# A change to a kernel

A Trainium2 kernel in Tile. Each change is traced through the code before it is run; then its result is given, and at the end why.

## The inputs

From the reference program:

~~~python
D_MODEL = 1024
BATCH = 1
SEQ = 512
DEPTH = 2
N_MIXERS = 2
CHUNK = 64
A_HEADS = 8
A_DK = 128
A_DV = 128
A_CONV = 5
A_W = A_HEADS * A_DK
A_VW = A_HEADS * A_DV
A_CONV_CH = 2 * A_W + A_VW
A_IN = 2 * A_W + 2 * A_VW + 4 * A_HEADS
B_HEADS = 4
B_DK = 128
B_DV = 256
B_RANK = 16
B_TAU = 16.0
B_KW = B_HEADS * B_DK
B_VW = B_HEADS * B_DV
B_IN = 2 * B_KW + 2 * B_VW + 2 * B_RANK
D_FF = 4 * D_MODEL
DEEPNORM_ALPHA = (2 * DEPTH) ** 0.25
DEEPNORM_BETA = (8 * DEPTH) ** -0.25
LN_EPS = 1e-5
RMS_EPS = 1e-6
N_A_LAYERS = (DEPTH + 1) // 2
N_B_LAYERS = DEPTH // 2
kernel_name = "hybrid_gdn_gla_deepnorm_encoder"
F32 = jnp.float32
_drawn_inputs = setup_inputs
def setup_inputs(seed: int = 0) -> dict:
    key = jax.random.key(seed)
    ks = jax.random.split(key, 20)
    nrm = jax.random.normal
    x = nrm(ks[0], (BATCH, SEQ, D_MODEL), F32)
    a_w_in = nrm(ks[1], (N_A_LAYERS, D_MODEL, A_IN), F32) * D_MODEL ** -0.5
    a_conv = nrm(ks[2], (N_A_LAYERS, A_CONV, A_CONV_CH), F32) * A_CONV ** -0.5
    a_alog = jnp.log(jax.random.uniform(ks[3], (N_A_LAYERS, 2, A_HEADS), F32, 1.0, 16.0))
    dt = jnp.exp(jax.random.uniform(ks[4], (N_A_LAYERS, 2, A_HEADS), F32, math.log(1e-3), math.log(1e-1)))
    a_dt_bias = dt + jnp.log(-jnp.expm1(-dt))
    a_norm_g = 1.0 + 0.02 * nrm(ks[5], (N_A_LAYERS, A_DV), F32)
    a_w_out = nrm(ks[6], (N_A_LAYERS, A_VW, D_MODEL), F32) * (A_VW ** -0.5 * DEEPNORM_BETA)
    b_w_in = nrm(ks[7], (N_B_LAYERS, D_MODEL, B_IN), F32) * D_MODEL ** -0.5
    b_gate_w2 = nrm(ks[8], (N_B_LAYERS, 2, B_RANK, B_KW), F32) * B_RANK ** -0.5
    b_gate_b = 0.1 * nrm(ks[9], (N_B_LAYERS, 2, B_KW), F32)
    b_norm_g = 1.0 + 0.02 * nrm(ks[10], (N_B_LAYERS, B_DV), F32)
    b_w_out = nrm(ks[11], (N_B_LAYERS, B_VW, D_MODEL), F32) * (B_VW ** -0.5 * DEEPNORM_BETA)
    ln1_g = 1.0 + 0.02 * nrm(ks[12], (DEPTH, D_MODEL), F32)
    ln1_b = 0.02 * nrm(ks[13], (DEPTH, D_MODEL), F32)
    mlp_w1 = nrm(ks[14], (DEPTH, D_MODEL, D_FF), F32) * D_MODEL ** -0.5
    mlp_w2 = nrm(ks[15], (DEPTH, D_FF, D_MODEL), F32) * (D_FF ** -0.5 * DEEPNORM_BETA)
    ln2_g = 1.0 + 0.02 * nrm(ks[16], (DEPTH, D_MODEL), F32)
    ln2_b = 0.02 * nrm(ks[17], (DEPTH, D_MODEL), F32)
    return {"x": x, "a_w_in": a_w_in, "a_conv": a_conv, "a_alog": a_alog, "a_dt_bias": a_dt_bias,
            "a_norm_g": a_norm_g, "a_w_out": a_w_out, "b_w_in": b_w_in, "b_gate_w2": b_gate_w2,
            "b_gate_b": b_gate_b, "b_norm_g": b_norm_g, "b_w_out": b_w_out, "ln1_g": ln1_g,
            "ln1_b": ln1_b, "mlp_w1": mlp_w1, "mlp_w2": mlp_w2, "ln2_g": ln2_g, "ln2_b": ln2_b}
def setup_inputs(seed=0):
    import zlib
    import numpy as np
    out = dict(_drawn_inputs(seed))
    spreads = {}
    factors = {'a_norm_g': 8.0, 'b_gate_b': 6.308, 'b_norm_g': 8.0}
    for name, (base, spread) in spreads.items():
        noise = np.random.default_rng([zlib.crc32(name.encode()), seed]).standard_normal(out[name].shape)
        drawn = base * np.exp(spread * noise) if base else spread * noise
        out[name] = __import__('jax').numpy.asarray(drawn.astype(out[name].dtype))
    for name, factor in factors.items():
        out[name] = (out[name] * factor).astype(out[name].dtype)
    return out
~~~

## The kernel

This version passes the check below. Parts that the changes do not touch are left out, as marked.

~~~python
import contextlib
import math
import numpy as np
import concourse.bass as bass
from concourse import mybir
from concourse.masks import make_identity
F32 = mybir.dt.float32
F32R = mybir.dt.float32r
BF16 = mybir.dt.bfloat16
F16 = mybir.dt.float16
AF = mybir.ActivationFunctionType
ALU = mybir.AluOpType
AX = mybir.AxisListType
PSUM = bass.MemoryType.PSUM
P = 128
S = 512
D = 1024
KT = D // P
NT = S // P
# ... lines 20 to 23 left out
class Ctx:
    def __init__(self, tc, nc, pools):
        self.tc, self.nc = tc, nc
        self.const, self.big, self.wst, self.whl, self.small = pools
        nc_ = nc
        self.ident = self.const.tile([P, P], F32, name="ident")
        make_identity(nc_, self.ident[:, :])
        self.xth = self.xtl = self.xt = None
        self.cols = None
        self.dma_i = 0
        nc.scalar.preload_act_table_set("natural_log_exp_and_others")
    def dma(self, out, in_):
        self.dma_i += 1
        eng = self.nc.sync
        eng.dma_start(out, in_)
    def exp_ln_after(self, ins):
        with self.tc.issue_after(ins.ins):
            self.nc.scalar.preload_act_table_set("natural_log_exp_and_others")
# ... lines 42 to 47 left out
    def in_order(self, engine):
        traced = self.nc.cur_bb.bb.instructions
        last = traced[-1]
        yield
        start = next(k for k in reversed(range(len(traced))) if traced[k] is last) + 1
        prev = None
        for i in list(traced[start:]):
            if i.engine == engine:
                if prev is not None:
# ... lines 57 to 61 left out
    def banks(self, **bufs):
        with contextlib.ExitStack() as es:
            self.psum = {tag: es.enter_context(self.tc.tile_pool(name="ps" + tag, bufs=n, space=PSUM))
                         for tag, n in bufs.items()}
            yield
    def bank(self, shape, dt, name, tag):
        return self.psum[tag].tile(list(shape), dt, name=name, tag=tag)
    def split(self, src, shape, pool=None):
        nc = self.nc
        if pool is None:
            hi = self.whl.tile(shape, F32R, name="wh", tag="wh")
            lo = self.whl.tile(shape, F32R, name="wl", tag="wl")
        else:
            pool, hi, lo, bufs = pool
            hi = pool.tile(shape, F32R, name=hi, tag=hi, bufs=bufs)
            lo = pool.tile(shape, F32R, name=lo, tag=lo, bufs=bufs)
# ... lines 78 to 87 stand in the diff
        return self.split(st, [P, 2, 512], pool)
    def mm3(self, ps, ah, al, bh, bl, start, stop, stick=False, **kw):
        mm = self.nc.tensor.matmul
        mm(ps, ah, bh, start=start, stop=False, **kw)
        with self.tc.high_priority() if stick else contextlib.nullcontext():
            mm(ps, ah, bl, start=False, stop=False, **kw)
            mm(ps, al, bh, start=False, stop=stop, **kw)
    def stack(self, src, times):
        nc = self.nc
        n = src.shape[-1]
        both = self.whl.tile([P, KT, n * (times + 1)], F32R, name="ws", tag="wh")
        hi = both[:, :, :n * times]
        if times > 1:
            nc.scalar.copy(hi.rearrange("p k (i n) -> p k i n", n=n), src.unsqueeze(2).to_broadcast([P, KT, times, n]))
        else:
            nc.scalar.copy(hi, src)
        self.low = nc.vector.tensor_tensor(both[:, :, n * times:], src, both[:, :, :n].bitcast(F32), ALU.subtract)
        return both, n * times
    def stacked(self, ps, w, n, xh, xl, start, stop):
        mm = self.nc.tensor.matmul
        mm(ps[:w.shape[-1]], w, xh, start=start, stop=stop, skip_group_check=True)
        mm(ps[:n], w[:, :n], xl, start=False, stop=stop, skip_group_check=True)
    def proj_cm(self, w, c0, tag, n=P, name="pj", parts=None):
        wh, wl = parts or self.wcols(w, c0, n)
        ps = self.bank([P, S], F32, name=name, tag=tag)
        for k in range(KT):
            self.mm3(ps[:n, :], wh[:, k, :], wl[:, k, :], self.xth[:, k, :], self.xtl[:, k, :],
                     k == 0, k == KT - 1)
        return ps
    def proj_halves(self, specs, between=None):
        between = between or {}
        out = [self.bank([P, S], F32, name=name, tag=tag) for _, name, tag in specs]
        for hf in range(2):
            sl = slice(hf * 256, hf * 256 + 256)
# ... lines 122 to 131 left out
    def new_x(self):
        self.xth = self.big.tile([P, KT, S], F32R, name="xth", tag="xth")
        self.xtl = self.big.tile([P, KT, S], F32R, name="xtl", tag="xtl")
    def xpose(self, t, src, tags=("tp",), qs=(0, 1), warm=None):
        nc = self.nc
        for q in qs:
# ... lines 138 to 143 left out
            hi = self.xth[:, 4 * q:4 * q + 4, t * P:(t + 1) * P]
            lo = self.xtl[:, 4 * q:4 * q + 4, t * P:(t + 1) * P]
            if self.cols is not None:
                cols, room = self.cols
# ... lines 148 to 152 left out
            last = nc.scalar.copy(hi, ps)
            nc.vector.tensor_tensor(lo, ps, hi.bitcast(F32), ALU.subtract)
        return last
    def xposes(self, t, *tags):
        src = self.xt[t]
# ... lines 158 to 162 left out
    def whiten(self, xs):
        nc = self.nc
        st = self.small.tile([P, 2, 6], F32, name="bst", tag="bst1", bufs=3)
# ... lines 166 to 196 left out
    def load_ln(self, g, b, tile, after=None):
        out = []
        for i in range(4):
            t = tile(i)
            src = (g, b)[i // 2]
# ... lines 202 to 206 left out
    def layernorm(self, z, out, par, last=False, split=1):
        nc = self.nc
        w = 512 // split
        st = self.small.tile([P, 2 * split, 6], F32, name="bst", tag=f"bst{split}", bufs=(4, 3, 2)[split])
        mv = self.small.tile([P, 2], F32, name="bmv", tag="bmv")
        rstd = self.small.tile([P, 1], F32, name="rstd", tag="rstd")
        for i in range(2 * split):
            nc.vector.bn_stats(st[:, i, :], z[i // split][:, i % split * w:i % split * w + w])
        nc.vector.bn_aggr(mv, st)
        self.rsqrt(rstd, mv[:, 1:2], 1, 1.0, LN_EPS)
        for q in range(2):
            nc.vector.scalar_tensor_tensor(out[q], z[q], mv[:, 0:1], par[q], ALU.subtract, ALU.mult)
        for q in range(2):
            if last or q == 0:
                nc.vector.scalar_tensor_tensor(out[q], out[q], rstd[:, 0:1], par[2 + q], ALU.mult, ALU.add)
            else:
                nc.scalar.mul(out[q], out[q], rstd[:, 0:1])
# ... lines 224 to 228 left out
    def out_part(self, w, ks, lhs, z, tag, hf):
        nc = self.nc
        ws = [self.wrows(w, k * P, hf * 512) for k in ks[::2]]
        for t in range(NT):
            ps = self.bank([P, 512], F32, name="oa", tag=tag)
            sl = slice(t * P, (t + 1) * P)
            for i, k in enumerate(ks):
                ah, al = lhs(k, sl)
                wh, wl = ws[i // 2]
                self.mm3(ps, ah, al, wh[:, i % 2, :], wl[:, i % 2, :], i == 0, i == len(ks) - 1)
            nc.vector.scalar_tensor_tensor(z[t][hf], z[t][hf], ALPHA, ps, ALU.mult, ALU.add)
    def out_pieces(self, w, ks, lhs, z, tag, halves=(0, 1), piece=2):
# ... lines 241 to 247 stand in the diff
                    wh, wl = ws[i // 2]
                    self.mm3(ps, ah, al, wh[:, i % 2, :], wl[:, i % 2, :], i == 0, i == len(ks) - 1)
                    if i == len(ks) - 1:
                        self.nc.vector.scalar_tensor_tensor(z[t][hf], z[t][hf], ALPHA, ps, ALU.mult, ALU.add)
                    if i % piece == piece - 1:
                        yield 0.68 * piece, 0.0
    def out_last(self, w, ks, lhs, z, tags, par, homes=None, xtags=("tp",), late=0, room=None):
        nc = self.nc
        homes = iter(homes or [None] * len(ks))
        ws = [[self.wrows(w, k * P, hf * 512, next(homes)) for k in ks[::2]] for hf in range(2)]
        banks = {}
        self.cols = room and (par, room)
        def part(t, hf, js):
            sl = slice(t * P, (t + 1) * P)
            if (t, hf) not in banks:
                banks[t, hf] = self.bank([P, 512], F32, name="ob", tag=tags[(2 * t + hf) % len(tags)])
                if not room:
                    nc.tensor.matmul(banks[t, hf], self.ident, z[t][hf], start=True, stop=False)
            for i in js:
                ah, al = lhs(ks[i], sl)
                wh, wl = ws[hf][i // 2]
                self.mm3(banks[t, hf], ah, al, wh[:, i % 2, :], wl[:, i % 2, :], room is not None and i == 0, i == len(ks) - 1)
        n, m = len(ks), len(ks) // 2
        with self.in_order(mybir.EngineType.PE) if late else contextlib.nullcontext():
            if late:
                for t in range(2):
                    for hf in range(2):
                        part(t, hf, range(m))
            for t in range(NT):
                for hf in range(2):
                    part(t, hf, range(m if late and t < 2 else 0, n))
                    if hf == 0 and 0 < late <= t:
                        self.xpose(t - late, self.xt[t - late], xtags)
                    if room:
                        nc.vector.tensor_tensor(self.xh(t)[hf], z[t][hf], banks[t, hf], ALU.add)
                if room:
                    self.whiten(self.xh(t))
                else:
                    self.layernorm([banks[t, hf] for hf in range(2)], self.xh(t), par, last=late and t == NT - 1)
                if not late:
                    self.xpose(t, self.xt[t], xtags)
        return [t for t in range(NT - late, NT)]
def mlp(c, w1, w2, g, b, left, before=None, out=None):
    tc, nc = c.tc, c.nc
    V, A, T = nc.vector, nc.scalar, nc.tensor
    G = 4
    GF = FF // G // P
    HF = GF // 2
    HT = S // 2
    with c.banks(pj=2, X=2, Y=2, Z=2), tc.tile_pool(name="mlp", bufs=2) as pool:
# ... lines 298 to 309 left out
        def raw():
            return pool.tile([P, 2, 512], F32, name="w2r", tag="w2r", bufs=8)
        def load(gi, i, j, after=None):
            for q in range(2):
                load_part(gi, i, j, q, after)
        def load_part(gi, i, j, q, after=None):
# ... lines 316 to 324 left out
        def t_pair(i):
            return tuple(pool.tile([P, HF, HT], F32R, name=f"t{2 * i + j}", tag=f"t{2 * i + j}", bufs=1) for j in range(2))
        def x_block(i, j):
            return tuple(t[:, HF * j:HF * j + HF, HT * i:HT * i + HT] for t in (c.xth, c.xtl))
        def combos():
            f = lambda t: t.bitcast(F32)
            tmp = pool.tile([P, 2, HF, HT], F32, name="tx", tag="h", bufs=3)
            u, v = tmp[:, 0], tmp[:, 1]
            a12, a21, a22 = x_block(0, 1), x_block(1, 0), x_block(1, 1)
            op = {1: x_block(0, 0), 2: a12, 4: a22}
            def pair_of(i, src, dst):
                A.copy(dst[0], src)
                V.tensor_tensor(dst[1], src, f(dst[0]), ALU.subtract)
                op[i] = dst
            def diff(out, a, b):
                V.tensor_tensor(out, f(a[0]), f(b[0]), ALU.subtract)
                V.tensor_tensor(out, out, f(a[1]), ALU.add)
                V.tensor_tensor(out, out, f(b[1]), ALU.subtract)
            def neg(out, a, b):
                V.scalar_tensor_tensor(out, a, -1.0, f(b[0]), ALU.mult, ALU.subtract)
                V.tensor_tensor(out, out, f(b[1]), ALU.subtract)
            diff(v, a22, a21)
            yield op
            pair_of(5, v, t_pair(0))
            yield op
            diff(u, op[1], a21)
            yield op
            neg(v, u, a22)
            yield op
            pair_of(6, v, t_pair(1))
            yield op
            if before:
                for t in range(NT):
                    c.affine(t, lnp)
                    yield op
            neg(v, v, a12)
            yield op
            pair_of(3, v, t_pair(2))
            yield op
            while not_done:
                yield op
            pair_of(7, u, a21)
        def urgent():
            return tc.high_priority()
        def pairs(op, hs):
            raws, ws = {}, {}
# ... lines 371 to 374 left out
                    raws[n, i] = t = c.wst.tile([P, KT, P], F32, name="wst", tag="wst")
# ... lines 376 to 396 left out
            def bank():
                return c.bank([P, S], F32, name="pq", tag="pj")[:, :HT]
# ... lines 399 to 404 left out
            for n in range(N):
# ... lines 406 to 414 left out
                Z = bank()
# ... lines 416 to 447 left out
        def pair(src, where="ah"):
            return c.split(src, [P, HF, HT], pool=ring(where))
        def add(t, hf, ps, op=ALU.add, cs=slice(0, 512)):
# ... lines 451 to 477 left out
        def seconds(hs, tail):
# ... lines 479 to 489 left out
            def banks(tag):
                return [c.bank([P, 512], F32, name="p" + tag, tag=tag) for _ in range(2)]
# ... lines 492 to 503 left out
            for m, (gi, i) in enumerate(seq):
# ... lines 505 to 507 left out
                Z = None if m == 0 else Z
                if m == 1:
                    Z = banks("Z")
# ... lines 511 to 538 left out
        def last(gi, hs):
# ... lines 540 to 577 left out
            def part(ps, t, hf, ks, cs=slice(0, 512)):
                sl = slice(t % 2 * P, t % 2 * P + P)
                for k in ks:
                    wh, wl = ws[4 * hf + k // 2]
                    ah, al = a[t // 2, k // HF]
                    c.mm3(ps[:, cs], ah[:, k % HF, sl], al[:, k % HF, sl], wh[:, k % 2, cs], wl[:, k % 2, cs],
                          k == 0, k == GF - 1)
# ... lines 585 to 613 left out
        specs = [(c.wcols(w1, f * P, pool=ring("ah") if f == 3 else None), "pj", ("pj", "pj", "X", "X")[f]) for f in range(4)]
        if before:
            rows = iter(pool.tile([P, 4, 4, P], F32, name="yt", tag="h", bufs=3)[:, i] for i in range(4))
# ... lines 617 to 621 left out
        with c.in_order(mybir.EngineType.PE), c.in_order(mybir.EngineType.Pool):
            hs = {0: h}
# ... lines 624 to 669 left out
        for _ in range(n):
# ... lines 671 to 675 left out
def sel_masks(c, pool, tmp, mark):
# ... lines 677 to 679 left out
    for w in (1, 2, 4, 8, 16, 32, 64, 128):
        f = tmp().rearrange("p (a b) -> p a b", b=w)
        first = nc.gpsimd.memset(f, 1.0)
# ... lines 683 to 690 left out
        if w != 2:
# ... lines 692 to 694 left out
            else:
                nc.gpsimd.tensor_tensor(prev, fl, prev, ALU.subtract)
# ... lines 697 to 700 left out
B_H, B_DV = 4, 256
class GlaConst:
    def __init__(self, c, pool, gate_b, norm_g, cols, ln):
        self.pool = pool
        self.load = lambda: (c.ln_cols(cols, *ln), self.fetch(c, pool, gate_b, norm_g))
    def fetch(self, c, pool, gate_b, norm_g):
        nc = c.nc
        self.gb = pool.tile([P, 2, B_H], F32, name="gb", bufs=1)
        ins = nc.gpsimd.dma_start(self.gb, gate_b.rearrange("n (h p) -> p n h", p=P), allow_slow_non_contiguous=True)
        c.after(ins, c.low)
        self.ngb = pool.tile([P, 2, B_H], F32, name="ngb", bufs=1)
        nc.gpsimd.tensor_scalar(self.ngb, self.gb, -1.0, None, ALU.mult)
        self.gcol = pool.tile([P, B_DV // P], F32, name="gcol", bufs=1)
        ins = nc.gpsimd.dma_start(self.gcol, norm_g.rearrange("(i p) -> p i", p=P), allow_slow_non_contiguous=True)
        c.after(ins, c.low)
# ... lines 716 to 729 stand in the diff
        gl3 = pool.tile([P, S], F32R, name="gl3", tag="gl3", bufs=1)
        nc.scalar.copy(gl3, gps)
        nc.vector.tensor_tensor(gl3[low, :], gps[low, :], gl3[low, :].bitcast(F32), ALU.subtract)
        w2f = c.wst.tile([P, 2, S], F32, name="w2f", tag="wst")
        nc.gpsimd.memset(w2f, 0.0)
        for d in range(2):
            for i in range(4):
                r = 32 * i + 16 * d
                c.dma(w2f[r:r + 16, d, :], gate_w2[d])
        low = slice(32, 64)
        w23 = pool.tile([P, 2, S], F32R, name="w23", tag="w23", bufs=1)
# ... lines 741 to 769 stand in the diff
                        heads[h + 1].gates(s // 32)
                level = heads[h + 1].levels() if h + 1 < H else iter(())
                heads[h].states(behind, level)
                after = heads[h].norm
            behind(2)
# ... lines 775 to 787 stand in the diff
        c, h = self.c, self.h
        V, A = c.nc.vector, c.nc.scalar
        gl3, w23, gb, ngb, _ = self.consts
        if d == 0:
            self.F = self.pool.tile([P, 2, S], F32, name="F", tag="F", bufs=2)
        ps = c.bank([P, S], F32, name="lg", tag="tp")
        c.nc.tensor.matmul(ps, w23[:, d, h * P:(h + 1) * P], gl3, start=True, stop=True)
        e = self.t2("ge", 1)
        A.activation(e, ps, AF.Abs, bias=gb[:, d, h:h + 1])
        A.activation(e, e, AF.Exp, scale=-1.0)
        A.activation(e, e, AF.Ln, bias=1.0)
        r = self.t2("gr", 1)
        A.activation(r, ps, AF.Relu, bias=ngb[:, d, h:h + 1], scale=-1.0)
        V.tensor_tensor(r, r, e, ALU.add)
        A.activation(self.F[:, 1 - d, :], r, AF.Exp, scale=-1.0 / 16.0)
    def qk(self, ps=None):
        c, h = self.c, self.h
        A = c.nc.scalar
# ... lines 806 to 813 stand in the diff
                        if k == KT - 1:
                            self.keep(i, t, bk)
                        yield
            else:
                self.keep(i, t, ps[i])
    def keep(self, i, t, ps):
        if i == 0:
# ... lines 821 to 853 stand in the diff
        t2 = self.t2
        F = self.F
        self.E = E = pool.tile([P, 2, S], F32, name="E", tag="E", bufs=1)
        c.nc.gpsimd.memset(E, 1.0)
        self.sc = sc = pool.tile([P, NT, P], F32, name="sc", tag="sc", bufs=2)
        def blk(t, s):
            return t.rearrange("p (b two s) -> p b two s", two=2, s=s)
        def diag(t, s):
            a = t[:, 0, :]
            return bass.AP(a.tensor, a.offset, [list(a.ap[0]), [2 * s, S // (2 * s)], [S + s, 2], [1, s]])
        def score(kh, qh):
            ps = c.bank([P, NT, P], F32, name="scp", tag="ac")
            for n in range(NT):
                sl = slice(n * P, (n + 1) * P)
                T.matmul(ps[:, n, :], kh[:, sl], qh[:, sl], start=True, stop=True)
            return ps
        def bm(s):
            return self.masks[s].unsqueeze(1).to_broadcast([P, NT, P])
        k2 = t2("ge", 1)
        A.mul(k2, k, 2.0)
        s = 1
        while s < P:
            qh = t2("qh")
            V.tensor_tensor(blk(qh, s), blk(q, s), diag(F, s), ALU.mult)
# ... lines 878 to 882 left out
            nb = S // (2 * s)
            def bc(i, half, idx):
                return blk(F[:, i, :], s)[:, :, half, idx:idx + 1].to_broadcast([P, nb, s])
# ... lines 886 to 888 left out
            a = F[:, 0, :]
            x = bass.AP(a.tensor, a.offset + s, [list(a.ap[0]), [2 * s, nb], [S - 1, 2], [0, s]])
            V.tensor_tensor(diag(F, s), diag(F, s), x, ALU.mult)
            yield s
            ps = score(kh, qh)
            if s == 1:
                A.copy(sc, ps)
                V.copy_predicated(sc, bm(0), score(k2, q))
            else:
# ... lines 898 to 904 stand in the diff
        kd, qd = [], []
        for d in range(2):
            x = t2(("ge", "gr")[d], 1)
            V.tensor_tensor(x, k, E[:, d, :], ALU.mult)
            kd.append(x)
        for d in range(2):
            x = t2("qd")
            V.tensor_tensor(x, q, F[:, 1 - d, :], ALU.mult)
            qd.append(x)
        kt = []
        for d in range(2):
            behind(1)
            ps = c.bank([P, NT, P], F32, name="kdp", tag="tp")
            for n in range(NT):
                T.transpose(ps[:, n, :], kd[d][:, n * P:(n + 1) * P], c.ident)
            o = pool.tile([P, NT, P], F32, name=f"kdt{d}", tag=f"kdt{d}", bufs=1)
            A.copy(o, ps)
# ... lines 922 to 924 left out
        for i in range(NT - 1):
            for d in range(2):
                if i < 2 and d == 0:
                    behind(1)
                n = i if d == 0 else NT - 1 - i
                ps = c.bank([P, B_DV], F32, name="stp", tag=("ac", "tp")[d])
                T.matmul(ps, kt[d][:, n, :], v[:, n, :], start=True, stop=True)
                nw = pool.tile([P, B_DV], F32, name=f"st{d}", tag=f"st{d}", bufs=3)
                if cur[d] is None:
                    A.copy(nw, ps)
                else:
                    tot = F[:, 1, n * P + P - 1:n * P + P] if d == 0 else F[:, 0, n * P:n * P + 1]
                    V.scalar_tensor_tensor(nw, cur[d], tot, ps, ALU.mult, ALU.add)
                states[d][n + 1 - 2 * d] = cur[d] = nw
        self.ss = c.small.tile([P, NT], F32, name="ss", tag="ss")
        self.ob = {}
        for n in (1, 2, 0, 3):
            behind(1)
            if n != 1 and n != 3:
                next(level, None)
            sl = slice(n * P, (n + 1) * P)
            ops = c.bank([P, B_DV], F32, name="op", tag=("ac", "tp")[n % 2])
            mm = [(sc[:, n, :], v[:, n, :])] + [(qd[d][:, sl], states[d][n]) for d in range(2) if n in states[d]]
            for i, (l, r) in enumerate(mm):
# ... lines 949 to 956 stand in the diff
        V, A, T = c.nc.vector, c.nc.scalar, c.nc.tensor
        gcol = self.consts[-1]
# ... lines 959 to 971 stand in the diff
NEG = -1e30
class GdnConst:
    def __init__(self, c, pool, pz, w_in, a_log, dt_bias, conv_w, norm_g, behind):
        self.c, self.pool = c, pool
        nc = c.nc
        G, V = nc.gpsimd, nc.vector
        self.cum = [pool.tile([P, P], F32, name=f"cum{d}", tag="vn", bufs=9) for d in range(2)]
        self.ones = pool.tile([P, P], F32, name="ones", tag="vn", bufs=9)
        V.memset(self.ones, 1.0)
        self.pz = pz
        self.eps = pool.tile([P, 2], F32, name="eps", bufs=1)
        V.memset(self.eps[:, 0:1], 1e-6)
        V.memset(self.eps[:, 1:2], math.log(0.5 * P * RMS_EPS))
        self.ng = pool.tile([P, 1], F32, name="ng", bufs=1)
        self.cw = pool.tile([P, 5, 24], F32, name="cw", bufs=1)
        with c.in_order(mybir.EngineType.Pool):
            self.gates(w_in, a_log, dt_bias, conv_w, norm_g, behind)
            self.masks()
    def tri(self, t, d, strict, keep, drop):
        G = self.c.nc.gpsimd
        first = G.memset(t, keep)
        G.affine_select(out=t, in_=t, compare_op=ALU.is_gt if strict else ALU.is_ge, fill=drop, base=0,
                        pattern=[[1 - 2 * d, P]], channel_multiplier=2 * d - 1)
        return first
    def masks(self):
        c, pool = self.c, self.pool
        G = c.nc.gpsimd
        self.idb = pool.tile([P, P], BF16, name="idb", bufs=1)
        G.tensor_copy(self.idb, c.ident)
# ... lines 1001 to 1045 left out
    def gates(self, w_in, a_log, dt_bias, conv_w, norm_g, behind):
        c, pool = self.c, self.pool
        nc = c.nc
        G, V = nc.gpsimd, nc.vector
        M = 4 * A_H
# ... lines 1051 to 1056 left out
        st = c.wst.tile([P, KT, M], F32, name="bst", tag="wst")
# ... lines 1058 to 1063 left out
        G.dma_start(self.ng, norm_g.unsqueeze(1), allow_slow_non_contiguous=True)
        with c.tc.issue_after(behind.ins):
            ws = c.stack(st, 1)
# ... lines 1067 to 1104 left out
        self.last = V.tensor_tensor(y, y, bc(coef, M), ALU.mult)
# ... lines 1106 to 1111 left out
        self.gc = pool.tile([P, NT, 2, 8], F32, name="gc", bufs=1)
# ... lines 1113 to 1118 left out
def gdn(c, w_in, conv_w, a_log, dt_bias, norm_g, w_out, ln_g, ln_b, x, gc):
    tc, nc = c.tc, c.nc
    with c.banks(ch=2, pj=3, tp=1, ac=2), tc.tile_pool(name="gdn", bufs=1) as pool:
# ... lines 1122 to 1125 left out
        last = load_x(c, x, ("ac", "ch", "tp"), pz[64])
        g = GdnConst(c, pool, pz, w_in, a_log, dt_bias, conv_w, norm_g, last)
        hi = [c.big.tile([P, 2, S], F32R, name=f"oh{t}", tag=f"xt{t}") for t in range(NT)]
        lo = [pool.tile([P, S], F32R, name="ol", tag="ol", bufs=A_H) for h in range(A_H)]
        heads = [GdnHead(c, pool, g, h, w_in, hi[h // 2][:, h % 2, :], lo[h]) for h in range(A_H)]
        lhs = lambda k, sl: (hi[k // 2][:, k % 2, sl], lo[k][:, sl])
        z = [[None, None] for t in range(NT)]
        early = list(range(6))
# ... lines 1134 to 1147 left out
        T = 41
# ... lines 1149 to 1185 left out
class GdnHead:
    def __init__(self, c, pool, g, h, w_in, ohi, olo):
        self.c, self.pool, self.g, self.h, self.w_in, self.ohi, self.olo = c, pool, g, h, w_in, ohi, olo
    def t2(self, name, bufs, dt=F32):
# ... lines 1190 to 1192 left out
    def bank(self, name, dt=F32, shape=(P, NT, P), tag="ac"):
        return self.c.bank(shape, dt, name, tag)
# ... lines 1195 to 1199 left out
        V, A, g = self.c.nc.vector, self.c.nc.scalar, self.g
# ... lines 1201 to 1206 left out
    def project(self, done):
        c, pool, g, h = self.c, self.pool, self.g, self.h
        A = c.nc.scalar
# ... lines 1210 to 1237 left out
    def rows(self, done):
        c, pool, g, h = self.c, self.pool, self.g, self.h
        V, A, T = c.nc.vector, c.nc.scalar, c.nc.tensor
# ... lines 1241 to 1256 left out
        A.activation(lnr, ssp, AF.Ln, bias=g.eps[:, 0:1])
        rw = c.small.tile([P, NT, 2], F32, name="rw", tag="rw")
        c0 = c.small.tile([P, NT, 2], F32, name="c0", tag="c0")
        self.cj = cj = c.small.tile([P, NT, 2], F32, name="cj", tag="cj")
        gc, lnb = g.gc[:, :, :, h], g.lnb[:, :, :, h]
        lk = lnr[:, 0, :].unsqueeze(2).to_broadcast([P, NT, 2])
        V.scalar_tensor_tensor(rw, lk, -0.5, gc, ALU.mult, ALU.add)
        rs = c.small.tile([P, NT, 6], BF16, name="rsp", tag="rsp")
# ... lines 1265 to 1279 left out
        A.activation(self.heps, self.heps, AF.Exp, bias=g.eps[:, 1:2])
        self.ew = c.small.tile([P, NT, 2], F32, name="neg", tag="neg")
# ... lines 1282 to 1287 left out
    def solve(self, done):
        c, pool, g, h = self.c, self.pool, self.g, self.h
        V, A, T, G = c.nc.vector, c.nc.scalar, c.nc.tensor, c.nc.gpsimd
# ... lines 1291 to 1318 left out
        ex, at = [], [self.t2("on", 2), kks]
        for d, ps in enumerate(eps):
# ... lines 1321 to 1358 left out
        def both(m, s):
            v = m.rearrange("p n (b two s) -> p (n b) two s", two=2, s=s)
            a, b = v[:, :, 0, :], v[:, :, 1, :]
            layout = [list(q) for q in a.ap]
            return bass.AP(a.tensor, a.offset, layout[:1] + [[b.offset - a.offset, 2]] + layout[1:])
# ... lines 1364 to 1385 left out
        ps = prod(ath, dd, 64, 0)
# ... lines 1387 to 1389 left out
        ps = prod(xd, pd, 64, 0)
# ... lines 1391 to 1404 left out
        qk = self.bank("qk")
# ... lines 1406 to 1425 left out
        ps = self.bank("ktp", tag="tp")
# ... lines 1427 to 1432 left out
    def recur(self, done):
        c, pool, g, h = self.c, self.pool, self.g, self.h
        V, A, T = c.nc.vector, c.nc.scalar, c.nc.tensor
# ... lines 1436 to 1439 left out
        def both(make):
            for d in range(2):
                make(d)
# ... lines 1443 to 1501 left out
    def finish(self, done):
# ... lines 1503 to 1506 left out
        V, A, T = c.nc.vector, c.nc.scalar, c.nc.tensor
        ss = c.small.tile([P, NT], F32, name="oss", tag="ss")
# ... lines 1509 to 1513 left out
        on = self.t2("fo", 1)
        V.tensor_tensor(on, op, rs_.unsqueeze(2).to_broadcast([P, NT, P]), ALU.mult)
        yield 1.6, 6.0
        otp = self.bank("otp", tag="ch")
        for n in range(NT):
            T.transpose(otp[:, n, :], on[:, n, :], c.ident)
        p = pool.tile([P, S], F32, name="p", tag="fo", bufs=1)
        V.scalar_tensor_tensor(p, otp.rearrange("p n i -> p (n i)"), g.ng[:, 0:1], self.sz, ALU.mult, ALU.mult)
        A.copy(self.ohi, p)
        V.tensor_tensor(self.olo, p, self.ohi.bitcast(F32), ALU.subtract)
# ... lines 1524 to 1527 left out
def body(tc, nc, a, out):
    with contextlib.ExitStack() as es:
        def pool(name, bufs, **kw):
            return es.enter_context(tc.tile_pool(name=name, bufs=bufs, **kw))
        c = Ctx(tc, nc, (pool("const", 1), pool("big", 1), pool("wst", 3), pool("whl", 3), pool("small", 3)))
        x = a["x"][0]
        with tc.tile_pool(name="gcst", bufs=1) as gp:
            cols = c.const.tile([P, 2, KT], F32, name="cols")
            gc = GlaConst(c, gp, a["b_gate_b"][0], a["b_norm_g"][0], cols, (a["ln1_g"][1], a["ln1_b"][1]))
            left = gdn(c, a["a_w_in"][0], a["a_conv"][0], a["a_alog"][0], a["a_dt_bias"][0], a["a_norm_g"][0],
                       a["a_w_out"][0], a["ln1_g"][0], a["ln1_b"][0], x, gc)
            mlp(c, a["mlp_w1"][0], a["mlp_w2"][0], a["ln2_g"][0], a["ln2_b"][0], left)
            left = gla(c, gc, a["b_w_in"][0], a["b_gate_w2"][0], a["b_w_out"][0], cols)
        mlp(c, a["mlp_w1"][1], a["mlp_w2"][1], a["ln2_g"][1], a["ln2_b"][1], left,
            (a["ln1_g"][1], a["ln1_b"][1]), out=out[0])
def kernel(**inputs):
# ... lines 1544 to 1550 stand in the diff
        arrays[f"in_{name}"] = v
        aps[name] = nc.dram_tensor(f"in_{name}", v.shape, mybir.dt.from_np(v.dtype), kind="ExternalInput").ap()
    out = nc.dram_tensor("out_0", (1, S, D), F32, kind="ExternalOutput").ap()
    with tile.TileContext(nc) as tc:
        body(tc, nc, aps, out)
    r = run_bass_kernel_spmd(nc, [arrays], core_ids=[0])
    return r.results[0]["out_0"]
~~~

## The check

Each version is built for the chip and then run in the instruction-level simulator with its race detector on. The run must end, and the outputs must be finite and agree with the reference within bounds. A version can fail by a data race, a semaphore race, a deadlock, NaN or inf, wrong values, a read of memory that it has not written, or a refusal by the build. The simulator fills memory that was never written with NaN and refuses most reads of bytes that still belong to an earlier tile. Tile gives a tile its slot at its first write; tiles of one tag take their slots in the order in which the code first writes them, while other ready work may be reordered; a deadlock over slots is found when the kernel is built.

## Change 1, to the kernel above

~~~diff
--- before.py
+++ after.py
@@ -78,10 +78,18 @@
         nc.scalar.copy(hi, src)
         self.low = nc.vector.tensor_tensor(lo, src, hi.bitcast(F32), ALU.subtract)
         return hi, lo
-    def wcols(self, w, c0, n=P, pool=None):
+    def split_by_dma(self, src, shape):
+        nc = self.nc
+        hi = self.whl.tile(shape, F32R, name="wh", tag="wh")
+        lo = self.whl.tile(shape, F32R, name="wl", tag="wl")
+        nc.scalar.copy(hi, src)
+        nc.scalar.mul(lo, hi.bitcast(F32), -1.0)
+        nc.gpsimd.dma_start(lo, src, accum_op=ALU.add)
+        return hi, lo
+    def wcols(self, w, c0, n=P, pool=None, by_dma=False):
         st = self.wst.tile([P, KT, n], F32, name="wst", tag="wst")
         self.dma(st, w[:, c0:c0 + n].rearrange("(k p) n -> p k n", p=P))
-        return self.split(st, [P, KT, n], pool)
+        return self.split_by_dma(st, [P, KT, n]) if by_dma else self.split(st, [P, KT, n], pool)
     def wrows(self, w, r0, c0, pool=None):
         st = self.wst.tile([P, 2, 512], F32, name="wst", tag="wst")
         self.dma(st, w[r0:r0 + 2 * P, c0:c0 + 512].rearrange("(k p) n -> p k n", p=P))
@@ -241,7 +249,7 @@
         for hf in halves:
             ws = [self.wrows(w, k * P, hf * 512) for k in ks[::2]]
             for t in range(NT):
-                ps = self.bank([P, 512], F32, name="oa", tag=tag)
+                ps = self.bank([P, 512], F32, name="oa", tag=tag[t % len(tag)] if isinstance(tag, tuple) else tag)
                 sl = slice(t * P, (t + 1) * P)
                 for i, k in enumerate(ks):
                     ah, al = lhs(k, sl)
@@ -716,14 +724,18 @@
 def gla(c, gc, w_in, gate_w2, w_out, cols):
     tc, nc = c.tc, c.nc
     H = B_H
-    with c.banks(ac=2, tp=2, pj=4), tc.tile_pool(name="gla", bufs=2) as pool:
-        oth = pool.tile([P, KT, S], F32R, name="oth", tag="oth", bufs=1)
-        otl = pool.tile([P, KT, S], F32R, name="otl", tag="otl", bufs=1)
+    with c.banks(ac=2, tp=2, X=2, Y=2), tc.tile_pool(name="gla", bufs=2) as pool:
+        o_tiles = {}
+        def o_pair(hs):
+            if hs not in o_tiles:
+                names = (("oth", "otl"), ("c7", "c3"))[hs]
+                o_tiles[hs] = [pool.tile([P, KT // 2, S], F32R, name=("oth", "otl")[i], tag=names[i], bufs=1) for i in range(2)]
+            return o_tiles[hs]
         gst = c.wst.tile([P, KT, 32], F32, name="gst", tag="wst")
         base = 2 * H * P + 2 * H * B_DV
         c.dma(gst, w_in[:, base:base + 32].rearrange("(k p) n -> p k n", p=P))
         specs = [(c.stack(gst, 3), "gps", "ac")]
-        specs += [(c.wcols(w_in, c0), nm, "pj") for c0, nm in ((0, "pjq"), (H * P, "pjk"))]
+        specs += [(c.wcols(w_in, c0), nm, "XY"[nm == "pjk"]) for c0, nm in ((0, "pjq"), (H * P, "pjk"))]
         with c.in_order(mybir.EngineType.PE):
             gps, *qk0 = c.proj_halves(specs, dict(zip(((2, 0), (2, 4)), c.xposes(NT - 1, "tp", "tp"))))
         low = slice(64, 96)
@@ -741,29 +753,33 @@
         nc.scalar.copy(w23, w2f)
         nc.vector.tensor_tensor(w23[low], w2f[low], w23[low].bitcast(F32), ALU.subtract)
         g = (gl3, w23, gc.gb, gc.ngb, gc.gcol)
-        heads = [GlaHead(c, pool, h, w_in, g, gc.masks, oth, otl) for h in range(H)]
+        heads = [GlaHead(c, pool, h, w_in, g, gc.masks, o_pair) for h in range(H)]
         z = [c.xh(t) for t in range(NT)]
-        lhs = lambda k, sl: (oth[:, k, sl], otl[:, k, sl])
+        lhs = lambda k, sl: tuple(t[:, k % 4, sl] for t in o_pair(k // 4))
         early = list(range(KT // 2))
+        vr = GlaValues(c, pool, w_in, heads)
         with c.in_order(mybir.EngineType.PE):
             list(heads[0].qk(qk0))
             heads[0].gates(0)
             heads[0].gates(1)
             def stream():
-                for h in range(H):
-                    yield from heads[h].vr()
-                    yield from heads[h + 1].qk() if h + 1 < H else c.out_pieces(w_out, early, lhs, z, "pj")
+                yield from vr.products(0)
+                yield from heads[1].qk()
+                yield from heads[2].qk()
+                yield from vr.products(2)
+                yield from heads[3].qk()
+                yield from c.out_pieces(w_out, early, lhs, z, ("X", "Y"))
             work = stream()
             def behind(n):
                 for _ in range(n):
                     next(work, None)
-            behind(8)
+            behind(14)
             after = None
             level = heads[0].levels()
             next(level)
             for h in range(H):
                 for s in level:
-                    behind(0 if s == 2 else 4 if s == 4 else 3)
+                    behind(FILL[h].get(s, 3))
                     if s == 8 and after:
                         after()
                     if s in (16, 32) and h + 1 < H:
@@ -775,13 +791,159 @@
             after()
             behind(99)
         c.new_x()
-        return c.out_last(w_out, list(range(KT // 2, KT)), lhs, z, ("pj",), cols,
-                          [None, (pool, "v", "sr", 2), (pool, "F", "F", 2), (pool, "v", "sr", 2)], late=2,
+        return c.out_last(w_out, list(range(KT // 2, KT)), lhs, z, ("X", "Y"), cols,
+                          [None, (pool, "c5h", "c5l", 1), (pool, "F", "F", 2), (pool, "c6h", "c6l", 1)], late=2,
                           room=lambda: pool.tile([P, 4, P], F32, name="yt", tag="kh", bufs=2))
+FILL = [{2: 0, 4: 4}, {2: 0, 4: 4}, {2: 0, 4: 4}, {2: 0, 4: 4}]
+class GlaValues:
+    ORDER = (1, 2, 5, 6, 7, 4, 3)
+    BY_DMA = (2, 7, 4, 3)
+    STEPS = {1: ((0, 0),), 5: ((0, 1),), 6: ((1, 1),), 4: ((1, 0),), 2: ((1, 0),), 7: ((0, 1), (1, 1)), 3: ((1, 1),)}
+    def __init__(self, c, pool, w_in, heads):
+        self.c, self.pool, self.w_in, self.heads = c, pool, w_in, heads
+        self.op = {}
+    def block(self, i, j):
+        hk, ht = KT // 2, S // 2
+        return tuple(t[:, hk * j:hk * j + hk, ht * i:ht * i + ht] for t in (self.c.xth, self.c.xtl))
+    def combos(self, u):
+        c, pool, op = self.c, self.pool, self.op
+        V, A = c.nc.vector, c.nc.scalar
+        f = lambda t: t.bitcast(F32)
+        K2, HT = KT // 4, S // 2
+        v = [pool.tile([P, K2, HT], F32, name="cv", tag=f"kdt{i}", bufs=1) for i in range(2)]
+        u = [u[:, i * K2:(i + 1) * K2, :] for i in range(2)]
+        part = lambda x, i: tuple(t[:, i * K2:(i + 1) * K2, :] for t in x)
+        a11, a12, a21, a22 = [self.block(i, j) for i in range(2) for j in range(2)]
+        op.update({1: a11, 2: a12, 4: a22})
+        def diff(out, a, b):
+            V.tensor_tensor(out, f(a[0]), f(b[0]), ALU.subtract)
+            V.tensor_tensor(out, out, f(a[1]), ALU.add)
+            V.tensor_tensor(out, out, f(b[1]), ALU.subtract)
+        def neg(out, a, b):
+            V.scalar_tensor_tensor(out, a, -1.0, f(b[0]), ALU.mult, ALU.subtract)
+            V.tensor_tensor(out, out, f(b[1]), ALU.subtract)
+        def pair_of(i, src, names):
+            op[i] = [pool.tile([P, KT // 2, HT], F32R, name=n, tag=n, bufs=1) for n in names]
+            for k in range(2):
+                hi, lo = part(op[i], k)
+                A.copy(hi, src[k])
+                V.tensor_tensor(lo, src[k], f(hi), ALU.subtract)
+        both = lambda fn, out, a, b: [fn(out[k], a[k] if isinstance(a, list) else part(a, k), part(b, k)) for k in range(2)]
+        both(diff, v, a22, a21)
+        yield
+        pair_of(5, v, ("c5h", "c5l"))
+        yield
+        both(diff, u, a11, a21)
+        yield
+        both(neg, v, u, a22)
+        yield
+        pair_of(6, v, ("c6h", "c6l"))
+        yield
+        t = [pool.tile([P, KT // 2, S], F32R, name=n, tag=n, bufs=1) for n in ("c7", "c3")]
+        for i, x, src in ((7, t[0], u), (3, t[1], v)):
+            if i == 3:
+                both(neg, v, v, a12)
+            op[i] = [x[:, :2, :].rearrange("p a (b t) -> p (a b) t", b=2), x[:, 2:, :].rearrange("p a (b t) -> p (a b) t", b=2)]
+            for k in range(2):
+                hi, lo = part(op[i], k)
+                A.copy(hi, src[k])
+                V.tensor_tensor(lo, src[k], f(hi), ALU.subtract)
+            yield
+    def products(self, h):
+        c, pool = self.c, self.pool
+        V, A, G = c.nc.vector, c.nc.scalar, c.nc.gpsimd
+        heads = self.heads[h:h + 2]
+        for x in heads:
+            x.vs = pool.tile([P, NT, 2 * B_DV], F32, name="vs", tag="vs", bufs=2)
+        vs = [x.vs for x in heads]
+        raw, ws = {}, {}
+        def fetch(t, i, j, q, add):
+            rows = slice((4 * i + 2 * q) * P, (4 * i + 2 * q + 2) * P)
+            v0 = 2 * B_H * P + (h + j) * B_DV
+            for n, c0 in enumerate((v0, v0 + B_H * B_DV)):
+                dst = t[:, :, n * B_DV:(n + 1) * B_DV]
+                src = self.w_in[rows, c0:c0 + B_DV].rearrange("(k p) n -> p k n", p=P)
+                if add:
+                    G.dma_start(dst, src, accum_op=ALU.add)
+                else:
+                    c.dma(dst, src)
+        def load(i, q):
+            if i in (5, 6, 4):
+                t = raw[1, q]
+            elif i == 1:
+                t = pool.tile([P, 2, 2 * B_DV], F32, name="ch", tag="ch", bufs=2)
+            else:
+                t = c.wst.tile([P, 2, 2 * B_DV], F32, name="wst", tag="wst")
+            for n, b in enumerate(self.STEPS[i]):
+                fetch(t, *b, q, n > 0 or i in (5, 6, 4))
+            raw[i, q] = t
+        def split(i, q):
+            t = raw[i, q]
+            ws[i, q] = c.split_by_dma(t, [P, 2, 2 * B_DV]) if i in self.BY_DMA else c.split(t, [P, 2, 2 * B_DV])
+        first = self.combos(vs[1][:, 0:2, :].rearrange("p a (b t) -> p (a b) t", b=2)) if h == 0 else iter(())
+        order = self.ORDER
+        for q in range(2):
+            load(1, q)
+        for q in range(2):
+            load(2, q)
+        for q in range(2):
+            split(1, q)
+            load(5, q)
+        next(first, None)
+        for m, i in enumerate(order):
+            nx = order[m + 1] if m + 1 < len(order) else None
+            if i == 1:
+                X = [c.bank([P, 2 * B_DV], F32, name="pjv", tag="X") for _ in range(2)]
+            elif i in (2, 5):
+                Y = [c.bank([P, 2 * B_DV], F32, name="pjv", tag="Y") for _ in range(2)]
+            bk = Y if i in (2, 5, 3) else X
+            for un in range(4):
+                q, j = divmod(un, 2)
+                if nx and j == 0:
+                    split(nx, q)
+                    nn = {2: 6, 5: 7, 6: 4, 7: 3}.get(nx if nx != 2 else None)
+                    if i == 1:
+                        pass
+                    if nx == 5:
+                        load(6, q)
+                        load(7, q)
+                    elif nx == 6:
+                        load(4, q)
+                    elif nx == 7:
+                        load(3, q)
+                if j == 1:
+                    next(first, None)
+                wh, wl = ws[i, q]
+                ah, al = self.op[i]
+                sl = slice(j * P, (j + 1) * P)
+                for k in (2 * q, 2 * q + 1):
+                    c.mm3(bk[j], ah[:, k, sl], al[:, k, sl], wh[:, k % 2, :], wl[:, k % 2, :],
+                          i in (1, 2, 5) and k == 0, k == 3, skip_group_check=True)
+                if q:
+                    with c.tc.high_priority():
+                        if i == 1:
+                            A.copy(vs[0][:, j, :], X[j])
+                        elif i == 2:
+                            V.tensor_tensor(vs[0][:, j, :], vs[0][:, j, :], Y[j], ALU.add)
+                        elif i == 5:
+                            A.mul(vs[1][:, 2 + j, :], Y[j], -1.0)
+                        elif i == 6:
+                            A.mul(vs[1][:, j, :], X[j], -1.0)
+                        elif i == 7:
+                            V.tensor_tensor(vs[1][:, 2 + j, :], vs[1][:, 2 + j, :], X[j], ALU.subtract)
+                        elif i == 4:
+                            A.copy(vs[0][:, 2 + j, :], X[j])
+                        else:
+                            V.tensor_tensor(vs[1][:, j, :], vs[1][:, j, :], Y[j], ALU.subtract)
+                if i == order[-1] and un == 3:
+                    for x in vs:
+                        last = A.activation(x[:, :, B_DV:], x[:, :, B_DV:], AF.Silu)
+                    c.exp_ln_after(last)
+                yield
 class GlaHead:
-    def __init__(self, c, pool, h, w_in, consts, masks, oth, otl):
+    def __init__(self, c, pool, h, w_in, consts, masks, o_pair):
         self.c, self.pool, self.h, self.w_in = c, pool, h, w_in
-        self.consts, self.masks, self.oth, self.otl = consts, masks, oth, otl
+        self.consts, self.masks, self.o_pair = consts, masks, o_pair
     def t2(self, name, bufs=2):
         return self.pool.tile([P, S], F32, name=name, tag=name, bufs=bufs)
     def gates(self, d):
@@ -806,8 +968,8 @@
         self.q, self.k = self.t2("q"), self.t2("k")
         for i, (t, nm) in enumerate(((self.q, "pjq"), (self.k, "pjk"))):
             if ps is None:
-                wh, wl = c.wcols(self.w_in, (i * B_H + h) * P)
-                bk = c.bank([P, S], F32, name=nm, tag="pj")
+                wh, wl = c.wcols(self.w_in, (i * B_H + h) * P, by_dma=True)
+                bk = c.bank([P, S], F32, name=nm, tag="XY"[i])
                 for k in range(KT):
                     c.mm3(bk, wh[:, k, :], wl[:, k, :], c.xth[:, k, :], c.xtl[:, k, :], k == 0, k == KT - 1)
                     if k % 2:
@@ -821,33 +983,6 @@
             self.c.nc.scalar.mul(t, ps, float(P) ** -0.5)
         else:
             self.c.nc.scalar.copy(t, ps)
-    def vr(self):
-        c, h, pool = self.c, self.h, self.pool
-        A = c.nc.scalar
-        v0 = 2 * B_H * P + h * B_DV
-        r0 = v0 + B_H * B_DV
-        self.v = pool.tile([P, NT, B_DV], F32, name="v", tag="v", bufs=2)
-        self.sr = pool.tile([P, NT, B_DV], F32, name="sr", tag="sr", bufs=2)
-        ps = None
-        for q in range(KT // 2):
-            st = c.wst.tile([P, 2, 2 * B_DV], F32, name="wst", tag="wst")
-            rows = slice(2 * q * P, 2 * (q + 1) * P)
-            for i, c0 in enumerate((v0, r0)):
-                c.dma(st[:, :, i * B_DV:(i + 1) * B_DV], self.w_in[rows, c0:c0 + B_DV].rearrange("(k p) n -> p k n", p=P))
-            wh, wl = c.split(st, [P, 2, 2 * B_DV])
-            if ps is None:
-                ps = [c.bank([P, 2 * B_DV], F32, name="pjv", tag="pj") for _ in range(NT)]
-            for t in range(NT):
-                sl = slice(t * P, (t + 1) * P)
-                for j in range(2):
-                    k = 2 * q + j
-                    c.mm3(ps[t], c.xth[:, k, sl], c.xtl[:, k, sl], wh[:, j, :], wl[:, j, :], k == 0, k == KT - 1)
-                if q == KT // 2 - 1:
-                    A.copy(self.v[:, t, :], ps[t][:, :B_DV])
-                    last = A.activation(self.sr[:, t, :], ps[t][:, B_DV:], AF.Silu)
-                    if t == NT - 1:
-                        c.exp_ln_after(last)
-                yield
     def levels(self):
         c, pool, q, k = self.c, self.pool, self.q, self.k
         V, A, T = c.nc.vector, c.nc.scalar, c.nc.tensor
@@ -898,7 +1033,8 @@
                 V.copy_predicated(sc, bm(s), ps)
             s *= 2
     def states(self, behind, level):
-        c, pool, q, k, v, sc = self.c, self.pool, self.q, self.k, self.v, self.sc
+        c, pool, q, k, sc = self.c, self.pool, self.q, self.k, self.sc
+        v = self.vs[:, :, :B_DV]
         V, A, T = c.nc.vector, c.nc.scalar, c.nc.tensor
         t2 = self.t2
         F, E = self.F, self.E
@@ -949,8 +1085,7 @@
                 T.matmul(ops, l, r, start=i == 0, stop=i == len(mm) - 1)
             o = pool.tile([P, B_DV], F32, name="o", tag="o", bufs=4)
             A.copy(o, ops)
-            sq = pool.tile([P, B_DV], F32, name="sq", tag="sq", bufs=1)
-            A.activation(sq, o, AF.Square, accum_out=self.ss[:, n:n + 1])
+            A.activation(ops, o, AF.Square, accum_out=self.ss[:, n:n + 1])
             self.ob[n] = o
     def norm(self):
         c, h = self.c, self.h
@@ -959,13 +1094,12 @@
         rs = c.small.tile([P, NT], F32, name="rs", tag="rs")
         c.rsqrt(rs, self.ss, NT, 1.0 / B_DV, RMS_EPS)
         for n, o in self.ob.items():
-            V.scalar_tensor_tensor(o, o, rs[:, n:n + 1], self.sr[:, n, :], ALU.mult, ALU.mult)
+            V.scalar_tensor_tensor(o, o, rs[:, n:n + 1], self.vs[:, n, B_DV:], ALU.mult, ALU.mult)
         for i in range(2):
             ps = c.bank([P, NT, P], F32, name="otp", tag="tp")
             for n in range(NT):
                 T.transpose(ps[:, n, :], self.ob[n][:, i * P:(i + 1) * P], c.ident)
-            hi = self.oth[:, 2 * h + i, :].rearrange("p (n t) -> p n t", n=NT)
-            lo = self.otl[:, 2 * h + i, :].rearrange("p (n t) -> p n t", n=NT)
+            hi, lo = [t[:, 2 * h % 4 + i, :].rearrange("p (n t) -> p n t", n=NT) for t in self.o_pair(h // 2)]
             A.mul(hi, ps, gcol[:, i:i + 1])
             V.scalar_tensor_tensor(lo, ps, gcol[:, i:i + 1], hi.bitcast(F32), ALU.mult, ALU.subtract)
 A_H = 8
@@ -1544,7 +1678,7 @@
     import concourse.bacc as bacc
     import concourse.tile as tile
     from concourse.bass_utils import run_bass_kernel_spmd
-    nc = bacc.Bacc("TRN2", target_bir_lowering=False, num_devices=1)
+    nc = bacc.Bacc("TRN2", target_bir_lowering=False, num_devices=1, dynamic_dma_scratch_size=4096)
     arrays, aps = {}, {}
     for name in _INS:
         v = np.ascontiguousarray(inputs[name])
~~~

### Trace

**1. The diff, hunk by hunk.**
- `split_by_dma`, `wcols(by_dma=)`: low half made by ScalarE negation plus an accumulating Pool DMA. Tags wh, wl.
- `out_pieces`: bank tag may be a tuple.
- `gla`: banks pj=4 become X=2, Y=2. oth/otl are halved, and the second half sits in tags c7/c3. The stream is reordered, and `behind(8)` becomes `behind(14)`.
- `out_last`: homes c5h/c5l, F, c6h/c6l.
- `GlaValues`: seven block products for two heads. New tags are vs (2 slots), ch (2), c5h, c5l, c6h, c6l, c7, c3; kdt0/kdt1 are borrowed.
- `qk`: by_dma, banks X and Y. `vr` is removed. `states` and `norm` read `self.vs`, sq becomes a write into `ops`, and hi/lo come through `o_pair`.
- `dynamic_dma_scratch_size=4096`.

**2. Does the block algebra close?** With A(token half, k half) and B(k half, head):
- op5=a22-a21, u=a11-a21, op6=a21-a11-a22, op7=u, op3=a11-a21+a22-a12, op4=a22.
- Weights are 1:B11, 5:B11+B12, 6:+B22, 4:+B21, 2:B21, 7:B12+B22, 3:B22.
- X runs P1, +P6, +P7, +P4. Y holds P2, then a new Y holds P5, then +P3.
- vs[0] low is P1+P2. vs[0] high is P1+P6+P7+P4, whose terms reduce to a21·B11+a22·B21.
- vs[1] high is -(P5+P1+P6+P7) = a21·B12+a22·B22. vs[1] low is -(P1+P6+P5+P3) = a11·B12+a12·B22.

All four are right. `start` is true only at k==0 of products 1, 2 and 5, so the other products add to bits already set, and each X[j] or Y[j] is a whole bank.

**3. Are the operands ready in `products(0)`?** The `next(first)` calls come once before the loop, then at un=1 and un=3 of each product. Call 2 builds op5 (product 1), call 5 builds op6 (product 2, un=3), and calls 6 and 7 build op7 and op3 (product 5). u lies in `vs[1][:,0:2]` and is last read at call 6, while `A.mul(vs[1][:, j, :], X[j], -1.0)` comes in product 6. Closed. The raw tiles in ch grow by accumulating DMAs traced after each split, so Tile sees the overlap.

**4. Is `split_by_dma` legal?** The Trainium skill's DMA page gives accumulation and casting to the Pool queue, which is the queue used here. It also says that a float32r destination always casts. It does not say whether the source is rounded before the add; if it were, lo would lose the remainder. This stays an open doubt.

**5. ACT square into PSUM.** `A.activation(ops, o, AF.Square, ...)` writes an fp32 PSUM bank after `A.copy(o, ops)` has read it. The PSUM page allows ScalarE 4-byte writes there. Closed.

**6. Space and scratch.** Removed in bytes per partition: oth/otl 32768, v/sr 16384, sq 1024, in all 50176. Added: halved oth/otl 16384, c7/c3 16384, c5 and c6 16384, vs 16384, ch 8192, in all 73728. Growth is 23552. The scratch setting's unit and the whole total cannot be formed from the printed lines. The hang page warns of too many Pool descriptors for the carveout; the load of `cw` is left out, so no finding follows.

**7. Stream item numbers.** `products` yields 7·4=28 times and `qk` yields 2·4=8.
- Items 1-28: products(0)
- 29-36: heads[1].qk
- 37-44: heads[2].qk
- 45-72: products(2)
- 73-80: heads[3].qk
- 81-96: out_pieces

**8. Consumption.** After `behind(14)` the count is 14. Head 0 goes through s=2,4,8,16,32,64 and takes 0+4+3·4=16, giving 30. `states` takes 2 in the kt loop, 2 at i=0 and 1, and 4 over n=(1,2,0,3), giving 38. For head 1, two `next(level, None)` calls have used s=1 and s=2, so s=4..64 takes 16, giving 54, and states(1) takes 55 to 62. Head 2's levels take 63 to 78.

Does this miscount? The old stream had 4·16+3·8+16=104 items, and the old consumption was 8+96+2=106 before the final `behind(99)`, so the counts agree. Lines 922 to 924 could only add to consumption if they held a `behind`.

**9. Are q, k and v ready by name?** states(0) starts at 30, and products(0) ended at 28. levels(1) first runs at n=2 of states(0), after item 36, just when heads[1].qk ends. states(2) starts at 78 against 72, and levels(3) starts at 84 against 80. All are ready.

**10. The slots of vs.** Tag vs has two slots for four tiles: A (head 0), B (head 1), C (head 2), D (head 3). C is first written at item 47, `A.copy(vs[0][:, j, :], X[j])` with un=2. A's last reader is heads[0].norm, called at s==8 of head 1 after item 45. So C takes A's slot.

**11. When can D be written?** D's first write is product 5 (m=2, un=2), item 44+11=55: `A.mul(vs[1][:, 2 + j, :], Y[j], -1.0)`. It needs B's slot. B is read by the matmuls of states(1), through `v = self.vs[:, :, :B_DV]`, and then by heads[1].norm at s==8 of head 2, after item 69. So D's write waits for all of those, which is harmless only if they can run.

**12. Does PE depend on D's write?** Product 6 (items 57-60) accumulates into X and finishes X[0] at item 59. `A.mul(vs[1][:, j, :], X[j], -1.0)` reads X[0] but also writes D, so it waits for B's release. Product 7 starts at item 61 (m=4, un=0) and its first matmul writes X[0], so it must wait for that read of X[0].

In states(1) the items fall at kt 55 and 56, i=0 and 1 at 57 and 58, then n=1 at 59, n=2 at 60, n=0 at 61, n=3 at 62. `behind(1)` precedes the `ops` matmuls of the same n. So the product 7 matmul is traced before `T.matmul(ops, l, r, ...)` for n=0 and n=3, and both of those read B.

**13. Can PE reorder around it?** The loop stands inside `with c.in_order(mybir.EngineType.PE)`, which goes through the traced PE instructions with `prev`. The lines that add the edge are left out, but the name and the loop form state a PE chain. The cycle is:
- product 7 on X[0] waits for A.mul into D
- A.mul into D waits for B's release
- B's release waits for the n=0 and n=3 output matmuls, and for norm(1), which needs their `ss`
- those matmuls wait behind product 7 in PE order

`high_priority` around the A.mul cannot give it a slot. Any extra `behind` in left-out lines would move item 61 earlier still and leave the cycle.

**14. Remaining places.** q2 is first written at item 40 and q0's last read is in states(0) before 31. c7/c3 pass to `o_pair(1)` at norm(2), after item 72. Homes c5h and c6h are free after product 6 of products(2). These close.

**15. Weighing.** The vs cycle follows from printed counts on every schedule that keeps PE order, and it is met while slots are assigned in the build. The float32r accumulating DMA and the small scratch are only possible faults. The forecast is that the build finds a deadlock over tag vs.

Verdict before the run: it deadlocks (chance of passing: 12 in 100).

### Result

The version deadlocked.

~~~text
DeadlockException: Deadlock detected!
Tile vs_9961 (needed by I-10210, InstActivation from kernel.py::929) is waiting for a slot of tag 'vs' (without tag= or offset=, a tile's tag is its name) of pool 'gla' (bufs=2); all of that tag's slots are held by vs_9235, vs_9960.
Tile E_10737 (needed by I-10738, InstMemset from kernel.py::992) is waiting for a slot of tag 'E' (without tag= or offset=, a tile's tag is its name) of pool 'gla' (bufs=1); all of that tag's slots are held by E_10306.
Tile qh_10377 (needed by I-10378, InstTensorTensor from kernel.py::1012) is waiting for a slot of tag 'qh' (without tag= or offset=, a tile's tag is its name) of pool 'gla' (bufs=2); all of that tag's slots are held by qh_10311, qh_10346.
Tile kh_10428 (needed by I-10429, InstTensorTensor from kernel.py::1015) is waiting for a slot of tag 'kh' (without tag= or offset=, a tile's tag is its name) of pool 'gla' (bufs=2); all of that tag's slots are held by kh_10348, kh_10379.
Tile wh_10384 (needed by I-10386, InstTensorCopy from kernel.py::85) is waiting for a slot of tag 'wh' (without tag= or offset=, a tile's tag is its name) of pool 'whl' (bufs=3); all of that tag's slots are held by wh_10232, wh_10277, wh_10323.
Tile wst_10604 (needed by I-10605, InstDMACopy from kernel.py::38) is waiting for a slot of tag 'wst' (without tag= or offset=, a tile's tag is its name) of pool 'wst' (bufs=3); all of that tag's slots are held by wst_10237, wst_10282, wst_10548.
If the tiles on a line above must be live at the same time, raise bufs= for their tag or give some of them another tag.
  line 1688, in kernel: with tile.TileContext(nc) as tc:
~~~

## Trying a fix

Steps 10 to 13 hold. `vs_9961` is D, waiting for B's slot (`vs_9235`); `vs_9960` is C. `E_10306`, head 2's `E`, is numbered before `wh_10323`, as item 61 after n=2 requires. A repair can hold item 61 until states(1) has traced its last output matmul; `FILL[1]` alone does that, without another 8192-byte slot.

~~~diff
--- before.py
+++ after.py
@@ -795,5 +795,5 @@
                           [None, (pool, "c5h", "c5l", 1), (pool, "F", "F", 2), (pool, "c6h", "c6l", 1)], late=2,
                           room=lambda: pool.tile([P, 4, P], F32, name="yt", tag="kh", bufs=2))
-FILL = [{2: 0, 4: 4}, {2: 0, 4: 4}, {2: 0, 4: 4}, {2: 0, 4: 4}]
+FILL = [{2: 0, 4: 4}, {2: 0, 4: 2}, {2: 0, 4: 4}, {2: 0, 4: 4}]
 class GlaValues:
     ORDER = (1, 2, 5, 6, 7, 4, 3)
~~~

Head 1's levels now take 14 items, so states(1) takes 53 to 60 and product 7 follows its output matmuls in PE order. The DVE reads in norm(1) can then free B. Readiness still holds: states(2) starts at 76 against 72, levels(3) at 82 against 80. Head 0 has no slack and is untouched. Hidden risks remain in the smaller scratch and the accumulating DMA into float32r, so the odds are moderate. Chance of passing: 66 in 100.

The patched version passed the check.

The run confirms that a program with two fewer stream items in head 1's levels builds and passes; it was not run on a chip. It does not show the SBUF total or the spare room. The counts of the try take lines 922 to 924, which are left out, to pull no item. Holding item 61 back is not the only repair: a third slot of `vs` would also break this cycle if the space allows, but that was not run. The patch cures the fault and gives up two items of overlap there, so later items come two later until the stream ends. Head 0 is a place to watch: `levels(1)` starts at item 36, exactly when `heads[1].qk` ends.

## Why change 1 failed

The case turns on the rule stated under the check, that a tile gets its slot at its first write, and on the fact that a slot frees only after the old tile's last use. An in-order engine must therefore not be given a wait on that first write ahead of its own work on the old tile.

Before the change each head had its own `v` and `sr`, made by `vr` one head at a time. Head 2's were first written at item 61 and head 3's at item 85, while norm(0) was traced after item 39 and norm(1) after item 63.

On a chip. The build stops while the instructions are being ordered, so no program exists and nothing reaches a chip.

The trace in hindsight. The forecast was right. Step 12 decided it, with the counts of steps 7, 8 and 11. Step 13 rested on the left-out lines of `in_order`; the slots named in the message, and the pass once item 61 was traced after the output matmuls of states(1), fit the PE chain that it assumed. The patched version keeps the float32r accumulating DMA and the scratch size of 4096, so neither doubt of steps 4 and 6 fails this check.

To carry over. When interleaved work shares a tag's slots with the stage that pulls it, number the items. Check that any instruction of an in-order engine that waits, directly or through others, on the first write into a reused slot is traced after that engine's work that the old tile's last use needs. The write itself may be traced earlier when nothing holds its own engine in order.
